# A change to a kernel

A Trainium2 kernel in raw Bass. Each change is traced through the code before it is run; then its result is given, and at the end why.

## The inputs

From the reference program:

~~~python
D_MODEL = 1024
BATCH = 1
SEQ = 512
DEPTH = 1
D_MIX = D_MODEL
D_LRU = D_MIX // 2
LRU_HEADS = 8
LRU_HEAD_DIM = D_LRU // LRU_HEADS
CONV_WIDTH = 4
LRU_C = 8.0
D_FOURIER = D_MIX - D_LRU
FOURIER_GROUPS = 4
FOURIER_GROUP_DIM = D_FOURIER // FOURIER_GROUPS
D_IN_PROJ = 2 * D_LRU + D_FOURIER
N_EXPERTS = 16
CAPACITY_FACTOR = 2
D_FF_EXPERT = 2 * D_MODEL
EPS = 1e-6
CHUNK = 64
LEFT_CHUNKS = 8
BAND_CHUNKS = LEFT_CHUNKS + 1
BAND = BAND_CHUNKS * CHUNK
N_HEADS = 8
HEAD_DIM = 64
ATTN_WIDTH = N_HEADS * HEAD_DIM
MAX_REL = 128
N_REL = CHUNK + MAX_REL
ATTN_SCALE = 1.0 / math.sqrt(HEAD_DIM)
NEG_INF = -1e30
SSM_WIDTH = 512
SSM_GROUP = 16
SSM_GROUPS = SSM_WIDTH // SSM_GROUP
SSM_STATE = 64
DT_MIN = 0.001
DT_MAX = 0.1
NORM_EPS = 1e-6
IN_COLS = 4 * ATTN_WIDTH + 2 * SSM_WIDTH + 2 * D_MODEL
SPLITS = list(np.cumsum([ATTN_WIDTH, ATTN_WIDTH, ATTN_WIDTH, ATTN_WIDTH, SSM_WIDTH, SSM_WIDTH, D_MODEL])[:])
_drawn_inputs = setup_inputs
def setup_inputs(seed=0):
    out = dict(first_inputs(seed))
    for name, value in second_inputs(seed + 1).items():
        if name != "x":
            out[name + "_2"] = value
    return out
def setup_inputs(seed=0):
    import zlib
    import numpy as np
    out = dict(_drawn_inputs(seed))
    spreads = {}
    factors = {'norm1_g': 3.136,
     'conv_b': 2.914,
     'lru_ba_f': 8.0,
     'lru_bx_f': 8.0,
     'lru_ba_b': 8.0,
     'lru_bx_b': 8.0,
     'norm2_g': 3.665,
     'normf_g': 2.712,
     'norm_gain_2': 8.0,
     'rel_bias_2': 8.0,
     'ssm_a_re_2': 64.0,
     'ssm_a_im_2': 64.0,
     'ssm_log_dt_2': 64.0,
     'ssm_b_re_2': 64.0,
     'ssm_b_im_2': 64.0,
     'ssm_c_re_2': 64.0,
     'ssm_c_im_2': 64.0,
     'b_glu_2': 53.947,
     'gate_bias_2': 40.359,
     'final_gain_2': 7.792}
    for name, (base, spread) in spreads.items():
        noise = np.random.default_rng([zlib.crc32(name.encode()), seed]).standard_normal(out[name].shape)
        drawn = base * np.exp(spread * noise) if base else spread * noise
        out[name] = __import__('jax').numpy.asarray(drawn.astype(out[name].dtype))
    for name, factor in factors.items():
        out[name] = (out[name] * factor).astype(out[name].dtype)
    return out
~~~

## The kernel

This version passes the check below. Parts that the changes do not touch are left out, as marked.

~~~python
from contextlib import ExitStack
import numpy as np
import concourse.bass as bass
from concourse import mybir
f32, f32r = mybir.dt.float32, mybir.dt.float32r
ALU = mybir.AluOpType
ACT = mybir.ActivationFunctionType
AX = mybir.AxisListType.X
P = 128
S = 512
D = 1024
TT = S // P
KT = D // P
LRU = D // 2
CT = LRU // P
CONV = 4
CONV_LEFT = CONV // 2
NE = 16
CAP = 2 * S // NE
# ... lines 20 to 29 left out
GRP, SG, NS = 32, 16, 64
T8 = P // SG
NCH = S // T8
# ... lines 33 to 41 left out
UNIT = 2048
RING = 12
RING2 = 3
B1_UNITS = 12
WIDE = 2 * UNIT
E_UNITS = 12
WIDE_RING = RING // 2
EARLY = 3
# ... lines 50 to 54 left out
TINY = -float(np.finfo(np.float32).tiny)
# ... lines 56 to 75 left out
        self.bank_full, self.unit_used = bank_full, unit_used
# ... lines 77 to 94 left out
def build(nc, x, cols_d, cst_d, wbd_d, w_in, dft_s, earlier_d, w_out, w_gate, w_up, w_down, gf_d, w_in2, relp,
          bc_d, w_glu, w_ao, w_so, w_out2, gfin_d, out, u_dram, y_dram, x_dram, l_dram):
    with ExitStack() as ctx:
        base = (nc.sbuf_base + 31) // 32 * 32
        ends = {}
        def area(name, off, *shape, parts=P, dtype=f32):
            n = int(np.prod(shape))
            assert off >= 0 and off + n <= SBUF, (name, off + n)
            ends[name] = off + -(-n // 8) * 8
            v = nc.alloc_sbuf_tensor_at(name, [P, n], dtype, offset=base + 4 * off)[0:parts, :]
            if len(shape) == 1:
                return v
            letters = "abcd"[:len(shape)]
            return v.rearrange(f"p ({' '.join(letters)}) -> p {' '.join(letters)}",
                               **dict(zip(letters[1:], shape[1:])))
        def area_r(name, off, *shape):
            return area(name, off, *shape, dtype=f32r)
        def flat(v):
            return v.rearrange("p a b -> p (a b)")
        ring = [area(f"ring{s}", s * UNIT, UNIT) for s in range(RING)]
        ring_r = [area_r(f"ring{s}_r", s * UNIT, UNIT) for s in range(RING)]
        wide = [area(f"wide{s}", s * WIDE, WIDE) for s in range(WIDE_RING)]
        xres = area("xres", RING * UNIT, TT, D)
        nrm = area("nrm", ends["xres"], TT, D)
        hT = area("hT", ends["nrm"], KT, S)
        hT_hi = area_r("hT_hi", ends["nrm"], KT, S)
        hT_lo = area_r("hT_lo", ends["xres"], KT, S)
        added, turned_rows = nrm, xres
        hT_lo2 = area_r("hT_lo2", RING * UNIT, KT, S)
        extra = area("extra", ends["xres"], WIDE)
        cols = area("cols", ends["hT"], NCOLS)
        cst = area("cst", ends["cols"], NCST)
        stat = area("stat", ends["cst"], 64)
        hbias = area("hbias", ends["stat"], 4 * CT + 3 * KT)
        kpos = area("kpos", ends["hbias"], 2 * CT)
        kneg = area("kneg", ends["kpos"], 2 * CT)
        eps = stat[:, 63:64]
        slot_row = area("slot_row", ends["kneg"], 1, dtype=mybir.dt.uint32)
        Z = ends["slot_row"]
        ident, dft, slotrow = cst[:, 0:P], cst[:, P:3 * P], cst[:, 3 * P:3 * P + CAP]
        group_of = cst[:, 3 * P + CAP:NCST]
        def col(name, i=0, n=1):
            return cols[:, COL[name] + i:COL[name] + i + n]
        mixT = area("mixT", Z, 2 * CT, S)
# ... lines 139 to 150 stand in the diff
        fold = area("fold", ends["hi_dft"], CT, HALF)
        sin_part = area("sin_part", ends["hi_dft"], CT, HB)
        swapped = area("swapped", max(ends["fold"], ends["sin_part"]), S)
        four_hi = area_r("four_hi", 0, 2, 2, CT, P)
        four_lo = area_r("four_lo", ends["four_hi"], 2, 2, CT, P)
        mid_hi = area_r("mid_hi", ends["four_lo"], CT, P)
        mid_lo = area_r("mid_lo", ends["mid_hi"], CT, P)
        aff = area("aff", Z, TT, NE + 2)
        posT = area("posT", ends["aff"], TT, NE + 2)
        sel = area("sel", ends["posT"], TT, CAP)
        gsel = area("gsel", ends["sel"], TT, 2, CAP)
        gselT = area("gselT", ends["gsel"], TT, P)
# ... lines 163 to 167 left out
        eo = area("eo", ends["actT"], 512)
        counted = area("counted", ends["gsel"], S)
# ... lines 170 to 173 left out
        slot_x2 = area("slot_x2", 11 * UNIT, 512)
        chosenT = area_r("chosenT", ends["gsel"], S)
        slot_hi, slot_lo = (area_r(n, ends["th"] + i * 512, 512) for i, n in enumerate(("slot_hi", "slot_lo")))
        lent = area("lent", ends["xinT"], WIDE)
# ... lines 178 to 189 stand in the diff
        zaT = area("zaT", 3 * UNIT, CT, S)
        zsT = area("zsT", 11 * UNIT, CT, S)
        gaT = area("gaT", 6 * UNIT, KT, S)
        assert ends["gaT"] <= RING * UNIT
        hi_b2 = [ring_r[s] for s in B2_HI]
        att_a = area("att_a", ends["xres"], 10 * P)
        att_b = area("att_b", ends["att_a"], 6 * P)
        att_c = area("att_c", 8 * UNIT, 4 * P)
        pT_b = area("pT_b", ends["att_c"], 10 * P)
        assert ends["pT_b"] <= 9 * UNIT
# ... lines 200 to 216 left out
        hbd = area("hbd", ends["ybuf"], 2, CGP, 2, NCH)
        tmp = area("tmp", ends["hbd"], 2, 512)
        wext = area("wext", ends["tmp"], 2, CGP, P)
        wc = area("wc", ends["wext"], 2, CGP, (T8 + 1) * SG)
        st = area("st", ends["wc"], 2, CGP, P)
        toep = area("toep", ends["st"], CG, P)
        gsT = area("gsT", ends["tmp"], KT, S)
        gfb = area("gfb", ends[f"early{EARLY - 2}"], D)
        prep = area("prep", ends["wext"], 24, GP)
        prot = area("prot", ends["prep"], 2, GP, NCH // 2)
        assert ends["gsT"] <= ends["toep"] and ends["prot"] <= ends["toep"]
        za_hi = area_r("za_hi", ends["pT"], CT, S)
        y_hi = area_r("y_hi", ends["za_hi"], CT, S)
        ga_hi = area_r("ga_hi", ends["pT"], KT, S)
        ys_hi = area_r("ys_hi", ends["bbd"], CT, S)
        za_lo, y_lo, ys_lo, ga_lo = (area_r(f"{n}_lo", ends[n] - w * S, w, S)
                                     for n, w in (("zaT", CT), ("qT", CT), ("kT", CT), ("gaT", KT)))
        assert ends["ga_hi"] <= ends["bbd"]
# ... lines 235 to 250 left out
        unit_used = sem("unit_used")
# ... lines 252 to 261 left out
        square_sum, root_mean, normed = sem("square_sum"), sem("root_mean"), sem("normed")
# ... lines 263 to 266 left out
        conv_ready, acts_ready, m2_ready, root_ready, lru_done = (
            sem("conv_ready"), sem("acts_ready"), sem("m2_ready"), sem("root_ready"), sem("lru_done"))
        gelu_in, gelu_tanh, gt_free = sem("gelu_in"), sem("gelu_tanh"), sem("gt_free")
        soft_in, soft_out, aff_ready, pos_ready = (
            sem("soft_in"), sem("soft_out"), sem("aff_ready"), sem("pos_ready"))
        earlier_in, sel_ready, gsel_ready, tanh_ready, act_ready = (
            sem("earlier_in"), sem("sel_ready"), sem("gsel_ready"), sem("tanh_ready"), sem("act_ready"))
# ... lines 274 to 392 left out
        def read(name, ins):
            ins.then_inc(bank_read[jobs.bank(name)], 1)
# ... lines 395 to 415 left out
        split_tiles = [f"{n}{k}" for n, w in (("xT", KT), ("four", 2), ("mix", CT), ("lru", CT), ("yT", KT), ("za", CT), ("y", CT),
                                              ("ys", CT), ("ga", KT)) for k in (Y_ORDER if n == "yT" else range(w))]
# ... lines 418 to 426 left out
        def high_stands(eng, tile):
            eng.wait_ge(hi_ready, split_tiles.index(tile) + 1)
        def both_stand(eng, tile):
            if tile in jobs.of:
                was_read(eng, tile)
            else:
                eng.wait_ge(lo_ready, in_sbuf.index(tile) + 1)
# ... lines 434 to 449 left out
        def _(sp):
            def load(unit, src, inner):
                s = slot_of(unit)
                if unit >= MOE_END:
# ... lines 454 to 456 left out
                    sp.wait_ge(unit_used, last + 1)
                    if v == SLOT8_BACK:
                        sp.wait_ge(*jobs.end(f"pv{PAIRS - 1}"))
                sp.dma_start(view(unit, inner), src).then_inc(ring_full[s], 16)
            for t in range(TT):
                sp.dma_start(xres[:, t, :], x[t * P:(t + 1) * P, :]).then_inc(x_in[t], 16)
            w_in_k = w_in.rearrange("(k p) n -> p k n", p=P)
            top_rows, rest_rows = slice(0, KT // 2), slice(KT // 2, KT)
            sp.dma_start(view(0, 256)[:, top_rows, :], w_in_k[:, top_rows, 0:256]).then_inc(ring_full[0], 16)
            sp.dma_start(view(0, 256)[:, rest_rows, :], w_in_k[:, rest_rows, 0:256]).then_inc(rest_in, 16)
# ... lines 467 to 471 left out
            sp.dma_start(ring[W_DFT][:, 0:NDFT], dft_s).then_inc(ring_full[W_DFT], 16)
            w_out_m = w_out.rearrange("(m p) n -> p m n", p=P)
            load(8, w_out_m[:, 4:6, :], D)
            sp.wait_ge(unit_used, 5)
            load(9, w_out_m[:, 6:8, :], D)
            load(10, w_out_m[:, 0:2, :], D)
            def load_halves(e, m, dst, arrived, i):
                if m < KT:
                    w, j = (w_gate, w_up)[m % 2], m // 2
                    src = w[bass.ds(e, 1), 2 * j * P:(2 * j + 2) * P, :].rearrange("a (p i) n -> p (a i n)", i=2)
                else:
                    j = m - KT
                    src = w_down[bass.ds(e, 1), 4 * j * P:(4 * j + 4) * P, :].rearrange("a (p i) n -> p (a i n)", i=4)
                sp.wait_ge(half_used[i], 1)
                sp.dma_start(dst[:, 0:UNIT], src[:, 0:UNIT]).then_inc(half_full[i], 16)
                sp.wait_ge(unit_used, B1_UNITS + i + 1)
                sp.dma_start(dst[:, UNIT:WIDE], src[:, UNIT:WIDE]).then_inc(arrived, 16)
            def load_expert(e, m, dst, arrived, parts=False):
                if m < KT:
                    w, j = (w_gate, w_up)[m % 2], m // 2
                    src = w[bass.ds(e, 1), 2 * j * P:(2 * j + 2) * P, :].rearrange("a (p i) n -> p (a i n)", i=2)
                else:
                    j = m - KT
                    src = w_down[bass.ds(e, 1), 4 * j * P:(4 * j + 4) * P, :].rearrange("a (p i) n -> p (a i n)", i=4)
                    if parts and j == 2:
                        sp.dma_start(dst[:, 0:2 * D], src[:, 0:2 * D]).then_inc(down_rows[2], 16)
                        dst, src = dst[:, 2 * D:], src[:, 2 * D:]
                    elif parts:
                        sp.dma_start(dst[:, 0:2 * D], src[:, 0:2 * D]).then_inc(down_rows[0], 16)
                        sp.dma_start(dst[:, 2 * D:3 * D], src[:, 2 * D:3 * D]).then_inc(down_rows[1], 16)
                        dst, src = dst[:, 3 * D:], src[:, 3 * D:]
                sp.dma_start(dst, src).then_inc(arrived, 16)
            def load_first(n):
                q = place(n)
                load_expert(0, n, moe_ring[q], moe_full[q])
            sp.wait_ge(unit_used, 7)
            load_first(0)
            sp.wait_ge(unit_used, 8)
# ... lines 510 to 516 stand in the diff
            load_first(3)
            load_first(4)
            sp.wait_ge(unit_used, 11)
            load_first(6)
# ... lines 521 to 531 stand in the diff
                    for m in range(E_UNITS):
                        n = (r + 1) * E_UNITS + m
                        q = place(n)
                        if first and q == MOE_RING + 1:
                            load_halves(r + 1, m, moe_ring[1], moe_full[1], 1)
                            continue
                        if first:
                            sp.wait_ge(unit_used, B1_UNITS + before_in_ring[q - MOE_RING] + 1)
                        else:
                            sp.wait_ge(unit_used, i * (TURN * E_UNITS) + (B1_UNITS + n - MOE_RING + 1))
# ... lines 542 to 549 left out
            for u, c in enumerate(order):
# ... lines 551 to 555 left out
                if u == RING2 - 1:
                    for t in range(TT):
                        sp.wait_ge(between, t + 1)
                        sp.dma_start(x_dram[t * P:(t + 1) * P, :], added[:, t, :]).then_inc(x_saved, 16)
            sp.wait_ge(x_saved, 16 * TT)
            sp.wait_ge(slot_x2_out, 16)
            sp.wait_ge(*jobs.end(f"pv{PAIRS - 1}"))
            sp.dma_start(added, x_dram.rearrange("(t p) n -> p t n", p=P)).then_inc(x_back, 16)
# ... lines 564 to 568 left out
            for o in range(2 * TT):
                t, h = o // 2, slice(o % 2 * 512, o % 2 * 512 + 512)
                sp.wait_ge(final_ready, o + 1)
                sp.dma_start(out[t * P:(t + 1) * P, h], added[:, t, h]).then_inc(stored, 16)
            sp.wait_ge(stored, 16 * 2 * TT)
        @block.tensor
        def _(pe):
# ... lines 576 to 655 left out
            def out_project(prefix, rows, unit0, ms, rows_ready, router=False):
                for u, m0 in enumerate(ms):
# ... lines 658 to 673 left out
                    if not tail:
                        last.then_inc(unit_used, 1)
# ... lines 676 to 756 left out
            def places():
                pe.wait_ge(pos_ready, 1)
# ... lines 759 to 781 left out
            def expert(e, turn, r, final=False):
# ... lines 783 to 832 left out
                if not final:
                    pe.wait_ge(sel_ready, e + 2)
# ... lines 835 to 842 left out
                pe.wait_ge(gsel_ready, e + 1)
# ... lines 844 to 850 left out
                for j in range(4):
                    parts, two = final and j == 3, final and j == 2
# ... lines 853 to 872 left out
                    last.then_inc(unit_used, 1)
# ... lines 874 to 906 left out
            pe.wait_ge(sel_ready, 1)
# ... lines 908 to 937 left out
            for u in range(2):
# ... lines 939 to 948 left out
                if u == 0:
                    last.then_inc(unit_used, 1)
# ... lines 951 to 1056 left out
        def _(act_e):
# ... lines 1058 to 1064 left out
            def deviations():
                act_e.wait_ge(eps_set, 1)
                act_e.activation(stat[:, 61:62], eps, ACT.Sqrt)
                for t in range(TT):
                    act_e.wait_ge(x_in[t], 16)
                    act_e.activation(nrm[:, t, :], xres[:, t, :], ACT.Square, scale=D ** -0.5,
                                     accum_out=stat[:, t:t + 1]).then_inc(square_sum, 1)
                    act_e.wait_ge(square_sum, t + 1)
                    act_e.activation(stat[:, 4 + t:5 + t], stat[:, t:t + 1], ACT.Sqrt, bias=eps).then_inc(deviation, 1)
            def scaled_hi(prefix, gain, order=range(KT)):
                for k in order:
                    full(act_e, f"{prefix}{k}")
                    tile_hi(hT_hi[:, k, :], bank[k][:, :], scale=col(gain, k))
            def copy_out(name, dst, src=None):
                full(act_e, name)
                read(name, act_e.activation(dst, bank[jobs.bank(name)][:, :] if src is None else src, ACT.Copy))
            def weights_hi(unit):
                loaded(act_e, unit)
                if unit == 9:
                    act_e.wait_ge(unit_used, 6)
# ... lines 1085 to 1091 stand in the diff
                    s = B2_HI[unit - M]
                    act_e.wait_ge(unit_used, last_of[s // 2] + 1)
                elif unit > M:
                    act_e.wait_ge(unit_used, unit - 1)
                act_e.activation(hi_of(unit), used(unit, ring[slot_of(unit)]), ACT.Copy).then_inc(w_hi, 1)
            def tile_hi(dst, src, **kw):
                act_e.activation(dst, src, ACT.Copy, **kw).then_inc(hi_ready, 1)
            deviations()
            loaded(act_e, 0)
            act_e.activation(hi_of(0)[:, 0:UNIT // 2], ring[0][:, 0:UNIT // 2], ACT.Copy).then_inc(w_hi, 1)
# ... lines 1102 to 1106 left out
            act_e.activation(kneg, kneg, ACT.Ln, bias=1.0).then_inc(lam_ln, 1)
            act_e.wait_ge(pad_zero, 1)
            def project_out(n):
                copy_out(f"in{n}", lrux[:, n, CONV_LEFT:CONV_LEFT + S] if n < CT else mixT[:, n if n < 8 else n - 8, :])
            def gates(c):
                if c == 0:
                    act_e.wait_ge(k_ready, 1)
                for d in range(2):
                    tile = gt[:, d, :, :]
                    if c:
                        act_e.wait_ge(gt_free, c)
                    for j in range(2):
                        name = f"lru{c}_{2 * d + j}"
                        full(act_e, name)
                        read(name, act_e.activation(tile[:, j, :], bank[jobs.bank(name)][:, :], ACT.Tanh, scale=0.5,
                                                    bias=hbias[:, (2 * d + j) * CT + c:(2 * d + j) * CT + c + 1]))
                    was_read(act_e, f"lru{c}_{2 * d}")
                    k = CT * d + c
                    act_e.activation(tile[:, 2, :], tile[:, 0, :], ACT.Exp, scale=kpos[:, k:k + 1],
                                     bias=kpos[:, k:k + 1])
                    act_e.activation(tile[:, 3, :], tile[:, 0, :], ACT.Tanh, scale=kneg[:, k:k + 1],
                                     bias=kneg[:, k:k + 1]).then_inc(decay_ready, 1)
                    act_e.wait_ge(decay_ready, 2 * c + d + 1)
                    act_e.activation(tile[:, 0, :], tile[:, 2, :], ACT.Square).then_inc(acts_ready, 1)
            def roots_of(c):
                for d in range(2):
                    act_e.wait_ge(m2_ready, 2 * c + d + 1)
                    act_e.activation(gt[:, d, 3, :], gt[:, d, 3, :], ACT.Sqrt).then_inc(root_ready, 1)
# ... lines 1135 to 1139 left out
            def gelu_tanhs(c):
                act_e.wait_ge(gelu_in, c + 1)
                act_e.activation(lrux[:, c, 0:S], lrux[:, c, 0:S], ACT.Tanh, scale=GELU_C * GELU_A).then_inc(gelu_tanh, 1)
            def gate_out(c):
# ... lines 1144 to 1146 left out
                act_e.activation(lrux[:, c, 0:S], mixT[:, c, :], ACT.Square).then_inc(gate_squared, 1)
# ... lines 1148 to 1190 left out
            for c in range(CT):
                act_e.wait_ge(lru_done, c + 1)
                tile_hi(mix_hi[c], mixT[:, c, :])
            weights_hi(11)
            for t in range(TT):
                def turned_out(hs):
                    for h in hs:
                        name = f"xb{t}_{h}"
                        copy_out(name, xT[h][:, :, t * P:(t + 1) * P],
# ... lines 1200 to 1203 left out
                if t:
                    act_e.wait_ge(square_sum, TT + t)
                else:
                    act_e.wait_ge(lru_done, CT)
                act_e.activation(squares, xres[:, t, :], ACT.Square,
                                 accum_out=stat[:, 8 + t:9 + t]).then_inc(square_sum, 1)
                if t < TT - 1:
                    turned_out((0, 1))
            copy_out("logitT", logT, bank[jobs.bank("logitT")][:, 0:P])
            act_e.wait_ge(soft_in, 1)
            act_e.activation(aff[:, :, 0:NE], aff[:, :, 0:NE], ACT.Exp).then_inc(soft_out, 1)
            copy_out("scoreT", score, bank[jobs.bank("scoreT")][0:NE, :])
            half = CAP * 4
            for part in range(2):
                copy_out(f"rows{part}", first_rows[:, half * part:half * part + half],
                         bank[jobs.bank(f"rows{part}")][:, 0:half])
            full(act_e, "posT")
            read("posT", act_e.activation(posT[:, :, 0:NE], bank[jobs.bank("posT")][:, 0:TT * NE].rearrange("p (t e) -> p t e", t=TT),
                                          ACT.Copy))
            def expert(e, final=False):
# ... lines 1224 to 1238 left out
                act_e.wait_ge(unit_used, e * E_UNITS + (B1_UNITS + KT - 1))
                for b in range(2):
                    act_e.activation(th[:, b, :], bank[1 + b][:, :], ACT.Tanh, scale=0.5).then_inc(tanh_ready, 1)
# ... lines 1242 to 1250 left out
                if not final:
                    act_e.wait_ge(unit_used, e * E_UNITS + (B1_UNITS + E_UNITS))
                    act_e.activation(eo, bank[7][:, :], ACT.Copy).then_inc(bank_read[7], 1)
# ... lines 1254 to 1260 left out
            act_e.wait_ge(unit_used, last_of[B2_HI[0] // 2] + 1)
            act_e.activation(hi_of(M)[:, 0:UNIT // 2], ring[slot_of(M)][:, 0:UNIT // 2], ACT.Copy)
            act_e.wait_ge(slot_root, 1)
            act_e.activation(slot_hi, th[:, 0, :], ACT.Copy, scale=stat[:, 50:51]).then_inc(slot_high, 1)
            act_e.activation(hi_of(M)[:, UNIT // 2:UNIT], ring[slot_of(M)][:, UNIT // 2:UNIT], ACT.Copy).then_inc(w_hi, 1)
# ... lines 1266 to 1268 left out
            act_e.activation(prep[:, 0, :], col("log_dt", 0, GP), ACT.Exp).then_inc(prep_exp, 1)
            act_e.wait_ge(prep_in, 2)
            act_e.activation(prep[:, 3, :], prep[:, 1, :], ACT.Exp).then_inc(prep_exp, 1)
            act_e.activation(prep[:, 4, :], prep[:, 1, :], ACT.Exp, scale=float(T8)).then_inc(prep_exp, 1)
            act_e.wait_ge(sin_arg, 1)
            act_e.activation(prep[:, 7, :], prep[:, 5, :], ACT.Sin, scale=0.5).then_inc(prep_sin, 1)
# ... lines 1275 to 1295 left out
            for i in range(STEPS):
# ... lines 1297 to 1308 left out
                for n in range(2):
                    name, g = f"gate{2 * i + n}", 2 * i + n
                    full(act_e, name)
                    src = bank[jobs.bank(name)][:, :]
                    if g < 2 * CT:
                        dst = (zaT if g < CT else zsT)[:, g % CT, :]
                        if g == CT:
                            act_e.wait_ge(slot_x2_out, 16)
                        act_e.activation(dst, src, ACT.Tanh, scale=0.5).then_inc(th_ready, 1)
                    else:
                        j = g - 2 * CT
                        dst = (gaT if j < KT else gsT)[:, j % KT, :]
                        if j == KT:
                            full(act_e, f"ssm{CT - 1}")
                        read(name, act_e.activation(dst, src, ACT.Tanh, scale=0.5, bias=hbias[:, 24 + j:25 + j]))
                if i % 2 == 1 and i < HEADS:
                    for b in range(3):
                        w, at = (4, 3, 3)[b] * P, (0, 4, 7)[b] * P
                        for h in (i - 1, i):
                            name = f"probT{h}_{b}"
                            copy_out(name, pTs[h % 2][:, at:at + w], bank[jobs.bank(name)][:, 0:w])
                if i % 2 == 0 and 0 < i < HEADS:
                    state_rows(i // 2)
# ... lines 1332 to 1341 left out
                if i in (GELU_STEP, GELU_STEP + 1):
                    cs = range(2 * (i - GELU_STEP), 2 * (i - GELU_STEP) + 2)
                    for c in cs:
                        act_e.wait_ge(ygelu_in, c + 1)
                        act_e.activation(tmp[:, c % 2, :], tmp[:, c % 2, :], ACT.Tanh, scale=GELU_C).then_inc(ytanh, 1)
# ... lines 1347 to 1349 left out
            weights_hi(M + 21)
            weights_hi(M + 22)
            for n in range(CT):
                name = f"glu{n}"
                if n == 0:
                    full(act_e, f"score{PAIRS - 1}_1")
                full(act_e, name)
                read(name, act_e.activation(ysT[:, n, :], bank[jobs.bank(name)][:, :], ACT.Tanh, scale=0.25,
                                            bias=hbias[:, 16 + CT + n:17 + CT + n]))
            weights_hi(M + 23)
            for c in range(CT):
                act_e.wait_ge(glu_ready, c + 1)
                tile_hi(ys_hi[:, c, :], ysT[:, c, :])
            for u in range(24, 27):
                weights_hi(M + u)
            for d in range(KT):
                act_e.wait_ge(merged, d + 1)
# ... lines 1367 to 1370 left out
            for o in range(2 * TT):
                was_read(act_e, f"fin{o}")
                h = slice(o % 2 * 512, o % 2 * 512 + 512)
                act_e.activation(turned_rows[:, o // 2, h], added[:, o // 2, h], ACT.Square, scale=D ** -0.5,
                                 accum_out=stat[:, 40 + o:41 + o]).then_inc(square_sum, 1)
                if o % 2:
                    t = o // 2
                    act_e.wait_ge(half_sum, t + 1)
                    act_e.wait_ge(square_sum, 2 * TT + o + 1)
                    act_e.activation(stat[:, 52 + t:53 + t], stat[:, 40 + o:41 + o], ACT.Sqrt,
                                     bias=stat[:, 48 + t:49 + t]).then_inc(deviation, 1)
        @block.gpsimd
        def _(pool):
# ... lines 1384 to 1388 left out
            def roots(n0, count0):
                for t in range(TT):
                    pool.wait_ge(square_sum, count0 + t + 1)
                    c = stat[:, n0 + t:n0 + t + 1]
                    link(pool.tensor_scalar(c, c, 1.0 / D, EPS, ALU.mult, ALU.add))
                    pool.tensor_tensor(stat[:, n0 + 4 + t:n0 + 5 + t], c, stat[:, 62:63], ALU.pow).then_inc(root_mean, 1)
            pool.memset(eps, EPS).then_inc(eps_set, 1)
            pool.memset(lrux, 0.0).then_inc(pad_zero, 1)
            link(pool.memset(stat[:, 62:63], -0.5))
            def swap(c):
                pool.wait_ge(conv_ready, c + 1)
                if c:
                    full(pool, f"lru{c - 1}_3")
                for a in range(2):
                    pool.dma_start(swapped[64 - 64 * a:128 - 64 * a, :], conv[64 * a:64 * a + 64, c, :]).then_inc(swap_in, 16)
            for c in range(CT):
                swap(c)
            pool.wait_ge(lru_done, CT)
            pool.dma_start(earlier, earlier_d).then_inc(earlier_in, 16)
            roots(8, TT)
            pool.wait_ge(unit_used, B1_UNITS + WIDE_RING + EARLY)
            pool.dma_start(gfb, gf_d.partition_broadcast(P)).then_inc(gf_in, 16)
            for t in range(TT):
                c, g = stat[:, 28 + t:29 + t], stat[:, 36 + t:37 + t]
                pool.wait_ge(x_sums, t + 1)
                link(pool.tensor_scalar(c, stat[:, 24 + t:25 + t], 1.0, EPS, ALU.mult, ALU.add))
# ... lines 1415 to 1433 left out
            pool.indirect_dma_start(x_dram.rearrange("t (a c) -> (t a) c", a=2),
                                    bass.IndirectOffsetOnAxis(ap=slot_row, axis=0), slot_x2, None).then_inc(slot_x2_out, 16)
# ... lines 1436 to 1492 left out
            for t in range(TT):
                c = stat[:, 48 + t:49 + t]
                pool.wait_ge(square_sum, 2 * TT + 2 * t + 1)
                pool.tensor_scalar(c, stat[:, 40 + 2 * t:41 + 2 * t], 1.0, EPS, ALU.mult, ALU.add).then_inc(half_sum, 1)
        @block.vector
        def _(dve):
# ... lines 1499 to 1516 left out
            def tile_lo(tile, dst, src, hi):
                high_stands(dve, tile)
                tt(dst, src, hi, ALU.subtract).then_inc(lo_ready, 1)
# ... lines 1520 to 1526 left out
            for t in range(TT):
                dve.wait_ge(deviation, t + 1)
                link(dve.reciprocal(stat[:, 4 + t:5 + t], stat[:, 4 + t:5 + t]))
                dve.tensor_scalar(nrm[:, t, :], xres[:, t, :], stat[:, 4 + t:5 + t], None, ALU.mult).then_inc(normed, 1)
            dve.wait_ge(cols_in, 16)
            link(dve.tensor_scalar(kneg, col("lam", 0, 2 * CT), -1.0, None, ALU.mult))
            tt(kneg, kneg, col("lam", 0, 2 * CT), ALU.max).then_inc(halves, 1)
            scaled_lo("xT", "g1", range(2), hT_lo)
            dve.wait_ge(rest_in, 16)
            dve.tensor_copy(hi_of(0)[:, UNIT // 2:UNIT], ring[0][:, UNIT // 2:UNIT]).then_inc(rest_high, 1)
            dve.wait_ge(rest_high, 1)
            weights_lo(0)
            scaled_lo("xT", "g1", range(2, KT), hT_lo)
            weights_lo(1)
            dve.tensor_scalar(hbias[:, 0:4 * CT], col("bias_lru", 0, 4 * CT), 0.5, None, ALU.mult)
            dve.tensor_scalar(hbias[:, 4 * CT:4 * CT + 3 * KT], col("b_glu", 0, 3 * KT), 0.5, None, ALU.mult)
            wr = col("w_router", 0, KT * 2 * NE).rearrange("p (k e) -> p k e", k=KT)
            tt(wr, wr, col("g2", 0, KT).unsqueeze(2).to_broadcast([P, KT, 2 * NE]), ALU.mult)
            dve.wait_ge(lam_ln, 1)
            link(dve.tensor_scalar(kpos, col("lam", 0, 2 * CT), 0.0, None, ALU.min))
            link(tt(kpos, kpos, kneg, ALU.subtract))
            link(dve.tensor_scalar(kpos, kpos, LRU_C / 2, None, ALU.mult))
            dve.tensor_scalar(kneg, kpos, -1.0, None, ALU.mult).then_inc(k_ready, 1)
            def convolved(c):
                was_read(dve, f"in{c}")
                o = conv[:, c, :]
                link(dve.tensor_scalar(o, lrux[:, c, 0:S], col("conv_w", c), col("conv_b", c), ALU.mult, ALU.add))
                for k in range(1, CONV):
                    last = stt(o, lrux[:, c, k:k + S], col("conv_w", k * CT + c), o, ALU.mult, ALU.add)
# ... lines 1556 to 1558 left out
            def recurrence_inputs(c):
                for d in range(2):
                    dve.wait_ge(acts_ready, 2 * c + d + 1)
                    stt(gt[:, d, 3, :], gt[:, d, 0, :], 1.0, gt[:, d, 3, :], ALU.add, ALU.mult).then_inc(m2_ready, 1)
# ... lines 1563 to 1565 left out
            def recurrence_scans(c):
# ... lines 1567 to 1573 left out
                tt(conv[:, c, :], gt[:, 0, 0, :], gt[:, 1, 0, :], ALU.add).then_inc(gt_free, 1)
# ... lines 1575 to 1590 left out
            def gated_lru(c):
                dve.wait_ge(gelu_tanh, c + 1)
                link(stt(mixT[:, c, :], lrux[:, c, 0:S], 1.0, mixT[:, c, :], ALU.add, ALU.mult))
                stt(mixT[:, c, :], mixT[:, c, :], 0.5, conv[:, c, :], ALU.mult, ALU.mult).then_inc(lru_done, 1)
            def gelu_cubes():
                for c in range(CT):
                    dve.wait_ge(gate_squared, c + 1)
                    g = lrux[:, c, 0:S]
                    stt(g, g, 1.0 / GELU_A, mixT[:, c, :], ALU.add, ALU.mult).then_inc(gelu_in, 1)
# ... lines 1600 to 1685 left out
            def gated(e):
                return tt(gsel, sel.unsqueeze(2).to_broadcast([P, TT, 2, CAP]),
                          aff[:, :, bass.ds(e, 1)].unsqueeze(3).to_broadcast([P, TT, 2, CAP]), ALU.mult)
# ... lines 1689 to 1705 left out
            dve.wait_ge(earlier_in, 16)
            full(dve, "row0")
            for t in range(TT):
                last = dve.scalar_tensor_tensor(counted, bank[jobs.bank("row0")][:, :], aff[:, t, 0:1],
                                                earlier[:, (TT - 1 - t) * P:(TT - 1 - t) * P + S], ALU.subtract, ALU.is_gt,
                                                accum_out=stat[:, 24 + t:25 + t])
                if t < TT - 1:
                    link(last)
            read("row0", last)
            was_read(dve, "row0")
# ... lines 1716 to 1722 stand in the diff
            first_gathered(1)
            top_scores(range(1, CAP // 8))
# ... lines 1725 to 1730 stand in the diff
            def slot_products(e, factor=0.5):
                for b in range(2):
                    dve.wait_ge(tanh_ready, 2 * e + (b + 1))
                    stt(th[:, b, :], th[:, b, :], 1.0, bank[1 + b][:, :], ALU.add, ALU.mult).then_inc(bank_read[1 + b], 1)
                dve.wait_ge(unit_used, e * E_UNITS + (B1_UNITS + KT))
# ... lines 1736 to 1738 left out
            def expert(e, plain=False, first=False):
# ... lines 1740 to 1743 left out
                dve.wait_ge(sel_ready, e + 2)
                if plain:
                    dve.tensor_copy(gsel, sel.unsqueeze(2).to_broadcast([P, TT, 2, CAP])).then_inc(gsel_ready, 1)
                else:
                    gated(e + 1).then_inc(gsel_ready, 1)
                filled(0, 0)
                if not plain:
                    dve.wait_ge(gsel_ready, e + 2)
                    select(e + 2).then_inc(sel_ready, 1)
# ... lines 1753 to 1771 left out
            for t in range(TT):
                for b in SCATTER[2 * t:2 * t + 2]:
                    dve.wait_ge(bank_read[b], LAST * EU[b] + moe_uses[b])
                tt(turned_rows[:, t, :], added[:, t, :], gfb, ALU.mult).then_inc(gained, 1)
# ... lines 1776 to 1780 left out
            for t in range(TT):
                dve.wait_ge(x_root, t + 1)
                stt(added[:, t, :], added[:, t, :], stat[:, 28 + t:29 + t], gfb, ALU.mult, ALU.mult).then_inc(between, 1)
            dve.wait_ge(gsel_ready, NE)
# ... lines 1785 to 1789 left out
            tt(slot_row, bank[6][:, 1:2], col("half"), ALU.add).then_inc(bank_read[6], 1)
# ... lines 1791 to 1793 left out
            dve.wait_ge(unit_used, MOE_END)
# ... lines 1795 to 1968 left out
            def scores_out(p, a):
                h = 2 * p + a
                for q in range(TT):
                    b, at = SCORE_AT[a, q]
                    name, nk, dst = f"score{p}_{b}", (q + 1) * P, att_tile(a, q)
                    full(dve, name)
                    src = bank[jobs.bank(name)][:, at:at + nk]
# ... lines 1976 to 1986 left out
                    dve.tensor_reduce(top_of(a, q), dst, AX, ALU.max, negate=True).then_inc(max_ready, 1)
# ... lines 1988 to 1990 left out
            for i in range(STEPS):
# ... lines 1992 to 2008 left out
                for n in range(2):
                    g = 2 * i + n
                    if g < 2 * CT:
                        name = f"gate{g}"
                        dst = (zaT if g < CT else zsT)[:, g % CT, :]
# ... lines 2014 to 2046 left out
                read(name, dve.tensor_scalar(tmp[:, 0, :], bank[jobs.bank(name)][:, :], 0.5, col("b_glu", c),
                                             ALU.mult, ALU.add))
# ... lines 2049 to 2095 left out
def lay_out(i):
# ... lines 2097 to 2107 left out
    parts = {
        "g1": tiles(f["norm1_g"]), "g2": tiles(f["norm2_g"]), "gb2": tiles(f["norm_gain_2"][0]),
        "conv_w": tiles(f["conv_w"].reshape(-1)), "conv_b": tiles(f["conv_b"]),
        "bias_lru": np.concatenate([tiles(f[n]) for n in ("lru_ba_f", "lru_bx_f", "lru_ba_b", "lru_bx_b")], 1),
        "lam": np.concatenate([tiles(f["lru_lam_f"]), tiles(f["lru_lam_b"])], 1),
        "b_glu": tiles(f["b_glu_2"][0]), "gate_b": tiles(f["gate_bias_2"][0]),
# ... lines 2114 to 2137 left out
    earlier = np.where(np.arange(S + (TT - 1) * P) <= (TT - 1) * P + np.arange(P)[:, None], TINY, 0.0).astype(np.float32)
# ... lines 2139 to 2146 left out
def kernel(**inputs):
# ... lines 2148 to 2151 left out
    for name, a in lay_out(inputs).items():
        a = np.ascontiguousarray(a)
        arrays[f"in_{name}"] = a
        args.append(nc.dram_tensor(f"in_{name}", a.shape, mybir.dt.from_np(a.dtype), kind="ExternalInput").ap())
    args.append(nc.dram_tensor("out", (S, D), f32, kind="ExternalOutput").ap())
    args.append(nc.dram_tensor("u_scratch", (LRU, T8, NCH), f32, kind="Internal").ap())
    args.append(nc.dram_tensor("y_scratch", (LRU, T8, NCH), f32, kind="Internal").ap())
    args.append(nc.dram_tensor("x_scratch", (S, D), f32, kind="Internal").ap())
    args.append(nc.dram_tensor("l_scratch", (CT, P, (2 * T8 - 1) * SG), f32, kind="Internal").ap())
# ... lines 2161 to 2163 left out
~~~

## The check

Each version is built for the chip and then run in the instruction-level simulator with its race detector on. The run must end, and the outputs must be finite and agree with the reference within bounds. A version can fail by a data race, a semaphore race, a deadlock, NaN or inf, wrong values, a read of memory that it has not written, or a refusal by the build. The simulator fills memory that was never written with NaN and refuses most reads of bytes that still belong to an earlier tile.

## Change 1, to the kernel above

~~~diff
--- before.py
+++ after.py
@@ -139,12 +139,11 @@
         lrux = area("lrux", ends["mixT"], CT, S + CONV)
         conv = area("conv", ends["lrux"], CT, S)
         gt = area("gt", ends["conv"], 2, 4, S)
-        ring.append(area("ring12", ends["conv"], UNIT))
-        ring_r.append(area_r("ring12_r", ends["conv"], UNIT))
-        hi_b1 = [ring_r[9], ring_r[5], ring_r[11], area_r("hi_out", ends["conv"] + UNIT, UNIT)]
+        last_slot = ends["conv"] - 48
+        ring.append(area("ring12", last_slot, UNIT))
+        ring_r.append(area_r("ring12_r", last_slot, UNIT))
+        hi_b1 = [ring_r[9], ring_r[5], ring_r[11], area_r("hi_out", ends["nrm"] + CT * S, UNIT)]
         squares = area("squares", ends["lrux"], D)
-        earlier = area("earlier", ends["squares"], S + (TT - 1) * P)
-        assert ends["earlier"] <= ends["conv"]
         mix_hi = [hT_hi[:, g, :] for g in range(CT)] + [area_r(f"mix_hi{g}", 3 * UNIT + g * S, S) for g in range(CT)]
         mix_lo = area_r("mix_lo", Z, 2 * CT, S)
         hi_dft = area_r("hi_dft", ends["gt"], NDFT)
@@ -178,12 +177,14 @@
         assert ends["lent"] == ends["eo"]
         first_rows = area("first_rows", ends["gsel"], 512)
         early = [area(f"early{EARLY - 1}", ends["nrm"], WIDE)]
-        late = [area(f"early{i}", ends["eo"] + i * WIDE, WIDE) for i in range(EARLY - 1)]
+        late = [area("early0", ends["eo"], WIDE), area("early1", ends["ring12"], WIDE)]
+        assert ends["early0"] <= ends["ring12"]
         early += late[::-1]
-        score = area("score", ends[f"early{EARLY - 2}"], S, parts=NE)
-        rank = area("rank", ends["score"], S, parts=NE)
-        top = area("top", ends["rank"], 8, parts=NE)
-        xT = [area("xT_a", ends["mixT"], KT // 2, S), area("xT_b", ends["gt"], KT // 2, S)]
+        earlier = area("earlier", ends["early1"], S + (TT - 1) * P)
+        top = area("top", ends["earlier"], 8, parts=NE)
+        score = area("score", ends["sel"], S, parts=NE)
+        rank = area("rank", ends["gsel"], S, parts=NE)
+        xT = [area("xT_a", ends["mixT"], KT // 2, S), area("xT_b", last_slot, KT // 2, S)]
         qT = area("qT", 0 * UNIT, CT, S)
         kT = area("kT", 1 * UNIT, CT, S)
         v_s = area("v_s", 2 * UNIT, TT, LRU)
@@ -510,7 +511,10 @@
             load_first(1)
             load_expert(0, EXTRA, extra, extra_full)
             sp.wait_ge(gt_free, CT)
+            high_stands(sp, f"lru{CT - 1}")
+            both_stand(sp, f"lru{CT - 1}")
             load(11, w_out_m[:, 2:4, :], D)
+            load_first(8)
             sp.wait_ge(unit_used, 9)
             load_first(2)
             sp.wait_ge(unit_used, 10)
@@ -521,11 +525,9 @@
             sp.wait_ge(unit_used, B1_UNITS)
             load_first(7)
             sp.wait_ge(*jobs.end("logitT"))
-            load_first(8)
+            load_first(9)
             sp.wait_ge(*jobs.end("logits"))
             load_expert(0, LENT, lent, lent_full)
-            sp.wait_ge(sel_ready, 1)
-            load_first(9)
             load_halves(0, E_UNITS - 1, moe_ring[0], moe_full[0], 0)
             def load_turn(i, first=False, final=False):
                 for r in range(TURN):
@@ -1085,7 +1087,7 @@
                 elif unit == 10:
                     act_e.wait_ge(unit_used, 8)
                 elif unit == 11:
-                    act_e.wait_ge(gt_free, CT)
+                    act_e.wait_ge(unit_used, 8)
                 elif unit in in_units[2:]:
                     act_e.wait_ge(unit_used, in_units[in_units.index(unit) - 2] + 1)
                 elif unit in (M, M + 1):
@@ -1716,7 +1718,6 @@
             tt(sel, stat[:, 24:28].unsqueeze(2).to_broadcast([P, TT, CAP]),
                slotrow.unsqueeze(1).to_broadcast([P, TT, CAP]), ALU.is_equal).then_inc(sel_ready, 1)
             dve.wait_ge(sel_ready, 1)
-            gated(0).then_inc(gsel_ready, 1)
             was_read(dve, "scoreT")
             top_scores(range(1))
             first_gathered(0)
@@ -1725,6 +1726,8 @@
             link(dve.tensor_scalar(score, score, -0.5, None, ALU.is_lt))
             link(dve.tensor_tensor_scan(rank, ones[0:NE, :].to_broadcast([NE, S]), score, 0.0, ALU.mult, ALU.add))
             tt(rank, rank, score, ALU.mult).then_inc(pos_ready, 1)
+            dve.wait_ge(pos_ready, 1)
+            gated(0).then_inc(gsel_ready, 1)
             was_read(dve, "posT")
             dve.wait_ge(gsel_ready, 1)
             select(1).then_inc(sel_ready, 1)
~~~

### Trace

1. The hunks in order.
 - Layout: ring12 and its f32r twin move to `last_slot = ends["conv"] - 48`. `hi_out` moves to `ends["nrm"] + CT * S`. `earlier` leaves its place behind `squares`.
 - Layout: early1 moves to `ends["ring12"]`, and `earlier` and `top` stand behind it. `score` goes on `ends["sel"]`, `rank` on `ends["gsel"]`, `xT_b` on `last_slot`.
 - SP: `load(11)` gains two waits on lru3, and `load_first(8)` follows it.
 - SP: `load_first(9)` goes behind `jobs.end("logitT")`, and `sp.wait_ge(sel_ready, 1)` is removed.
 - ACT: unit 11's weights wait for `unit_used` 8 in place of `gt_free` CT.
 - DVE: `gated(0)` moves after `rank`, behind `pos_ready` 1.

2. Offsets in words. xres is 24576..28672, nrm 28672..32768, hT and hT_hi 32768..36864. From Z: mixT 0..4096, lrux (4·516) 4096..6160, conv 6160..8208, gt 8208..12304. `last_slot` is Z+8160, so ring12 and xT_b are both Z+8160..10208. `squares` is Z+6160..7184. aff 0..72, posT ..144, sel ..400, gsel ..912, gselT ..1424. If xinT is KT·CAP = 512 words (its line is left out), it ends at 1936, and lent and eo end at 6032. Then early0 is Z+6032..10128, which meets `assert ends["early0"] <= ends["ring12"]`. early1 is Z+10208..14304, earlier ..15200, top ..15208, gfb ..15328.

3. Does gfb still fit? It grows from Z+15248 to Z+15328, 320 bytes. `SBUF`, NCOLS and NCST are left out, so the total cannot be formed. This stays open as a small risk.

4. Does ring12 damage conv's last 48 words, conv[:, 3, 464:512]? The last reader is `stt(mixT[:, c, :], mixT[:, c, :], 0.5, conv[:, c, :]...).then_inc(lru_done, 1)` with c = 3. `load(11)` now waits on `high_stands(sp, "lru3")`. ACT does `wait_ge(lru_done, c + 1)` before each `tile_hi(mix_hi[c], ...)`, so a standing lru3 follows lru_done 4. The 48 words are dead by then.

5. Can the new waits lock? lru3's high part is made on ACT before `weights_hi(11)`, so that side needs no unit 11. The low part is on DVE, and its order against `weights_lo(11)` is left out. Nothing printed shows a cycle.

6. Is `hi_out` at 34816..36864 free? It covers hT_hi[:, 4:8]. mix_hi uses hT_hi[:, 0:4] and then `3 * UNIT`, so they are disjoint. ACT writes it after `unit_used` 8, when the input projection has been consumed. The later load into early2, on the same bytes, waits for `B1_UNITS` = 12, after unit 11's product. The lost `gt_free` wait is covered, since ACT already held lru_done 4 in program order.

7. `load_first(8)`: E_UNITS is 12; EXTRA and LENT go elsewhere and the last unit goes into `moe_ring[0]` a second time, leaving nine units for the first loads of six wide slots and three early ones. By that order unit 7 takes early2, 8 early1 and 9 early0 (`place` is left out). early1 covers gt's tail and the DFT areas. `gt_free` 4 and lru3 standing end the gt readers. `mix` and `four` precede `lru` in `split_tiles`, which orders the DFT readers. xT_b ends exactly where early1 starts, so the missing logitT wait is harmless for it.

8. `score` on gsel and `rank` on gselT. DVE runs `top_scores`, the scan, then `tt(rank, rank, score, ALU.mult).then_inc(pos_ready, 1)`, waits for pos_ready 1, and only then `gated(0)` overwrites score's bytes. `first_rows` shares rank's bytes, and the scan comes after `first_gathered(1)` on DVE. Does gselT overwrite rank before PE has read it? PE's expert waits `sel_ready, e + 2`, and `select(1)` follows `was_read(dve, "posT")`, hence PE's reading of rank. PE first needs gsel_ready 1 after that, so the move locks nothing. `select(1)` overwrites sel only after `dve.wait_ge(gsel_ready, 1)`.

9. `earlier` and `top` under gfb. The gfb DMA waits for unit_used 12 + 6 + 3 = 21, in expert work behind `sel_ready`, so `earlier` is read by then. top's last use on DVE precedes rank, which precedes the `sel_ready` 2 that PE needs inside its expert. No fault there.

10. `load_first(9)` into early0, Z+6032..10128. It covers xT_b (read by logitT, hence the kept wait), the dead conv, and `squares` at Z+6160..7184. Who writes squares last? ACT, `act_e.activation(squares, xres[:, t, :], ACT.Square, ...).then_inc(square_sum, 1)` with t = 3. The removed `sel_ready` 1 covered this: the selection rests on the scores, which appear to take the root means that Pool computes in `roots(8, TT)` after `square_sum` TT + 4. Does `jobs.end("logitT")` cover it as well?

11. ACT's loop. For t = 0, 1, 2 the Square comes first and then `turned_out((0, 1))`, under `if t < TT - 1`. For t = 3 no call follows the Square, and the next line after the loop is `copy_out("logitT", ...)`. ACT's t = 3 copies into xT must therefore stand in lines 1200 to 1203, before the Square, or be made on another engine. In both cases xT can be complete while the t = 3 Square is still to run.

12. logitT reads xT and the router weights. The root mean enters later, since Pool's `roots` count square_sum, so nothing printed makes PE wait for the eighth square_sum. PE's end of logitT and ACT's Square of t = 3 are then unordered. SP passes `sp.wait_ge(*jobs.end("logitT"))` and issues unit 9's 16 KiB per partition over the squares being written. Nothing else on SP helps: `unit_used` 12 concerns the projection, and the logits wait stands after this load. The Trainium skill's overview page says engines run in parallel and synchronise only through semaphores, so ACT's place in its own stream does not protect these bytes. A late Square would also spoil expert weights.

13. Weighing. The moves of score, rank, gsel, ring12 and hi_out close on printed waits. The room for gfb and DVE's order around unit 11 are unseen. The fault met first is the DMA of unit 9 against ACT's last write of `squares`, a write-write race left open by removing `sel_ready` 1. It could be closed only by an unseen PE wait or by the unseen lines 1200 to 1203. The forecast is a data race.

Verdict before the run: it fails with a data race (chance of passing: 36 in 100).

### Result

The version failed with a data race.

~~~text
RaceCondition: Single-core race (core 0)
WRITE(xT_b_143) without proper synchronization with prior op READ(ring12_r_98) which is PE instruction #609, but this WRITE is only synchronized with PE instructions through #608.
Prior Instruction I-1411 :  PE Matmult out=[dt.float32@bank5_set:[[512, 128], [1, 512]]] in=[dt.float32r@ring12_r_98_set:[[2048, 128], [1, 512]], dt.float32r@hT_hi_82_set+1280:[[4096, 128], [1, 128]]] start_tensor_calc=False stop_tensor_calc=False tile_size=(128, 128) tile_position=(0, 0) 
Current Instruction I-5250 : ACT Activation wait:S[bank_full2]>=7 out=[dt.float32@xT_b_143_set:[[2048, 128], [512, 4], [1, 128]]] in=[dt.float32@bank2_set:[[512, 128], [1, 512]], 0, 1, 0] func=ActivationFunctionType.Copy  update:S[bank_read2]++1
~~~

## Trying a fix

The message sets ACT's I-5250, a Copy from `bank2` into `xT_b`, against PE's I-1411, instruction #609. ACT waits for `bank_full2` 7, which covers PE only through #608. #609 reads `ring12_r` with `hT_hi` at 1280 = 2·512 + 256, the tokens of t = 2. The copy starts at offset 0, the tokens of t = 0. The change put both areas on `last_slot`; before it, `xT_b` stood behind `gt`. PE likely interleaves the last unit with the transposes, so making ACT wait for the whole unit could lock. Another place avoids that. Behind `xT_a`, `xT_b` is Z+6144..8192, which requires moving `squares`. Behind early1, `squares` fills gfb's 1024 words, provided Pool loads `earlier` after the squares. That also clears unit 9's load of `squares`.

~~~diff
--- before.py
+++ after.py
@@ -144,5 +144,4 @@
         ring_r.append(area_r("ring12_r", last_slot, UNIT))
         hi_b1 = [ring_r[9], ring_r[5], ring_r[11], area_r("hi_out", ends["nrm"] + CT * S, UNIT)]
-        squares = area("squares", ends["lrux"], D)
         mix_hi = [hT_hi[:, g, :] for g in range(CT)] + [area_r(f"mix_hi{g}", 3 * UNIT + g * S, S) for g in range(CT)]
         mix_lo = area_r("mix_lo", Z, 2 * CT, S)
@@ -181,9 +180,11 @@
         assert ends["early0"] <= ends["ring12"]
         early += late[::-1]
+        squares = area("squares", ends["early1"], D)
         earlier = area("earlier", ends["early1"], S + (TT - 1) * P)
         top = area("top", ends["earlier"], 8, parts=NE)
         score = area("score", ends["sel"], S, parts=NE)
         rank = area("rank", ends["gsel"], S, parts=NE)
-        xT = [area("xT_a", ends["mixT"], KT // 2, S), area("xT_b", last_slot, KT // 2, S)]
+        xT = [area("xT_a", ends["mixT"], KT // 2, S)]
+        xT.append(area("xT_b", ends["xT_a"], KT // 2, S))
         qT = area("qT", 0 * UNIT, CT, S)
         kT = area("kT", 1 * UNIT, CT, S)
@@ -1407,6 +1408,6 @@
                 swap(c)
             pool.wait_ge(lru_done, CT)
+            roots(8, TT)
             pool.dma_start(earlier, earlier_d).then_inc(earlier_in, 16)
-            roots(8, TT)
             pool.wait_ge(unit_used, B1_UNITS + WIDE_RING + EARLY)
             pool.dma_start(gfb, gf_d.partition_broadcast(P)).then_inc(gf_in, 16)
~~~

Only the last 32 words of `xT_b` still meet ring12. They belong to tokens 480 to 511, copied for t = 3, whose transposes should follow the last reads of the unit's weights. Pool's `roots` reach `square_sum` 8 before `earlier` is loaded, and no area ends beyond gfb. Left open: the DFT areas under the new `squares`, a left-out use of `ends["squares"]`, and a second race behind the first. Passing is somewhat likelier than not. Chance of passing: 66 in 100.

The patched version passed the check.

The pass bears out the parting of `xT_b` from ring12; it was not run on a chip. That cures the fault. The 32 words still shared rest on order: the try guessed from left-out lines that t = 3's transposes follow the last weight reads. Pool now issues the load of `earlier` only behind its four waits on `square_sum`. "No area ends beyond gfb" can be checked in the printed lines for the moved areas only. Moving `squares` was not tested alone.

## Why change 1 failed

The overview page's rule decides: engines synchronise only through semaphores, so a write by one engine to words that another engine still has to read must be ordered behind that read by semaphores. Before the change distance protected these: `ring12` stood at `ends["conv"]`, Z+8208..10256, and `xT_b` at `ends["gt"]`, Z+12304..14352. With both on `last_slot`, a chip could be harmed too: PE could multiply by transposed activations in place of weights.

The trace in hindsight. The outcome was reached by a wrong cause. Step 2 wrote that "ring12 and xT_b are both Z+8160..10208", but no step tested those two against each other; step 4 tested ring12 against conv only.

Step 13 is false twice. "The moves of score, rank, gsel, ring12 and hi_out close on printed waits": no printed wait orders the `xT_b` copies behind PE's reads of `ring12_r`. "The fault met first is the DMA of unit 9": the check stopped at PE's weights and ACT's copy.

Steps 10 to 12, on `squares` under early0, rested on lines 1200 to 1203 and PE's unseen waits; no run settles that race. The patched version lacks it, since `squares` stands behind early1. Step 3's doubt about space is settled, since the build reached simulation.

To carry over. When a layout change makes two names overlap, even in part, pair the last accesses of the one, reads and writes alike, with the first writes of the other, on every engine and DMA, and find the waits that order them; here a loop over token tiles kept the weights live while earlier tiles' results were already being copied out.
